# A change to a kernel

A Trainium2 kernel in Tile. Each change is traced through the code before it is run; then its result is given, and at the end why.

## The inputs

From the reference program:

~~~python
D_MODEL = 1024
BATCH = 1
SEQ = 256
DEPTH = 2
GRID_W = 64
CTX_LEN = 256
MIX_WIDTH = D_MODEL
N_BRANCH = 3
HEAD_DIM = 128
ATT_HEADS = MIX_WIDTH // HEAD_DIM
ATT_KV_HEADS = ATT_HEADS // 4
ATT_WIDTH = ATT_HEADS * HEAD_DIM
KV_WIDTH = ATT_KV_HEADS * HEAD_DIM
Q_BLOCK = 128
ROPE_THETA = 10000.0
HG_KDIM = 128
HG_HEADS = MIX_WIDTH // HG_KDIM
HG_VDIM = MIX_WIDTH // HG_HEADS
HG_KWIDTH = HG_HEADS * HG_KDIM
HG_VWIDTH = HG_HEADS * HG_VDIM
HG_CHUNK = 64
HG_MIN_F = 1e-6
HY_WIDTH = MIX_WIDTH
HY_ORDER = 2
HY_SHORT = 3
HY_BANDS = 16
HY_EMB = 1 + 2 * HY_BANDS
HY_FILTER_HIDDEN = 64
HY_FAST_DECAY = 0.3
HY_SLOW_DECAY = 1.5
HY_TARGET = 1e-2
HY_MIN_DECAY = math.log(HY_TARGET) / HY_SLOW_DECAY
HY_MAX_DECAY = math.log(HY_TARGET) / HY_FAST_DECAY
D_FF = 4 * D_MODEL
EPS = 1e-6
F32 = jnp.float32
IN_TOTAL = (ATT_WIDTH + 2 * KV_WIDTH + 3 * HG_KWIDTH + 2 * HG_VWIDTH
            + (HY_ORDER + 1) * HY_WIDTH + N_BRANCH * D_MODEL)
_first_inputs = setup_inputs
~~~

The reference program's inputs, by name, type and shape:

~~~text
x: float32 [1, 256, 1024]
c: float32 [1, 1024]
ctx: float32 [1, 256, 1024]
c_ctx: float32 [1024]
ada_w: float32 [2, 1024, 6144]
ada_b: float32 [2, 6144]
norm1_g: float32 [2, 1024]
norm2_g: float32 [2, 1024]
w_in: float32 [2, 1024, 12800]
q_norm_g: float32 [2, 128]
k_norm_g: float32 [2, 128]
hg_lb_raw: float32 [2, 2, 1024]
hg_norm_g: float32 [2, 128]
hy_short_w: float32 [2, 3, 3072]
hy_short_b: float32 [2, 3072]
hy_filt_w1: float32 [2, 33, 64]
hy_filt_b1: float32 [2, 64]
hy_filt_w2: float32 [2, 64, 64]
hy_filt_b2: float32 [2, 64]
hy_filt_w3: float32 [2, 64, 4096]
hy_freq: float32 [2, 2, 64]
hy_bias: float32 [2, 2, 1024]
w_branch: float32 [2, 3, 1024, 1024]
w_out: float32 [2, 1024, 1024]
w_mlp1: float32 [2, 1024, 4096]
w_mlp2: float32 [2, 4096, 1024]
~~~

## The kernel

This version passes the check below. Parts that the changes do not touch are left out, as marked.

~~~python
import heapq
import math
import re
from contextlib import ExitStack, contextmanager
from itertools import chain
from types import SimpleNamespace
import numpy as np
import concourse.bass as bass
import concourse.tile as tile
from concourse import mybir
from concourse.masks import make_identity
F32 = mybir.dt.float32
F32R = mybir.dt.float32r
U8 = mybir.dt.uint8
AF = mybir.ActivationFunctionType
ALU = mybir.AluOpType
AX = mybir.AxisListType
P = 128
D = 1024
KT = D // P
NL = 256
NC = 256
NT = NL + NC
DEPTH = 2
HEADS = 8
EPS = 1e-6
MIN_F = 1e-6
ATT_SCALE = P ** -0.5
C_Q, C_K, C_V = 0, 1024, 1280
C_HQ, C_HF, C_HB, C_HI, C_HG = 1536, 2560, 3584, 4608, 5632
C_HY = 6656
C_GT = 9728
PAR = {}
_off = 0
for _n, _w in (("n1g", 16), ("n2g", 16), ("qg", 2), ("kg", 2), ("lbraw", 32), ("hgn", 2),
               ("sw", 2 * 72), ("sb", 2 * 24), ("hb", 2 * 16), ("adab", 96)):
    PAR[_n] = (_off, _w)
    _off += _w
NPAR = _off
RING = 66
WBUF = 4
LOOK = 4
FIRST = 9
AHEAD = 2
MARGIN = 16
WINDOW = 400
GATE = 8
CAPS = {"ring": RING, "raw": WBUF, "whi": WBUF, "wlo": WBUF, "small": 32, "psum": 8}
class VT:
    __slots__ = ("name", "shape", "dt", "pool", "real", "slot", "left", "writer", "readers", "end", "live", "n")
    def __init__(self, name, shape, dt, pool):
        self.name, self.shape, self.dt, self.pool = name, tuple(shape), dt, pool
        self.real = self.slot = None
        self.left = 0
        self.writer, self.readers = None, []
        self.end = 0.0
        self.live = False
class View:
    __slots__ = ("vt", "path", "shape")
    def __init__(self, vt, path=(), shape=None):
        self.vt, self.path, self.shape = vt, path, tuple(shape if shape is not None else vt.shape)
    def __getitem__(self, idx):
        ix = idx if isinstance(idx, tuple) else (idx,)
        shp = []
        for i, n in enumerate(self.shape):
            if i >= len(ix):
                shp.append(n)
            elif isinstance(ix[i], slice):
                shp.append(len(range(*ix[i].indices(n))))
        return View(self.vt, self.path + (("getitem", idx),), shp)
    def rearrange(self, pat, **kw):
        l, r = (x.strip() for x in pat.split("->"))
        tok = lambda x: [g.strip("()").split() for g in re.findall(r"\([^)]*\)|\S+", x)]
        size = dict(kw)
        for g, n in zip(tok(l), self.shape):
            known = [size[a] for a in g if a in size]
            for a in g:
                if a not in size:
                    size[a] = n // int(np.prod(known)) if known else n
        return View(self.vt, self.path + (("rearrange", (pat, kw)),), [int(np.prod([size[a] for a in g])) for g in tok(r)])
    def unsqueeze(self, d):
        shp = list(self.shape)
        shp.insert(d, 1)
        return View(self.vt, self.path + (("unsqueeze", d),), shp)
    def to_broadcast(self, shape):
        return View(self.vt, self.path + (("to_broadcast", shape),), shape)
    def ap(self):
        a = self.vt.real
        for m, x in self.path:
            if m == "getitem":
                a = a[x]
            elif m == "rearrange":
                a = a.rearrange(x[0], **x[1])
            else:
                a = getattr(a, m)(x)
        return a
    def free(self):
        return int(np.prod(self.shape[1:]))
class Op:
    __slots__ = ("eng", "calls", "cost", "prio", "succ", "ndep", "ready", "allocs", "uses", "start", "fin", "seq", "lat")
ENGS = ("tensor", "vector", "scalar", "gpsimd", "sync")
PSUM_CAP = {"pd": 3, "pm": 6}
HELD_CAP = {"att": 2, "adaps": 1, "po": 2, "fsum": 1, "ss": 1}
class Plan:
    def __init__(self, tc):
        self.tc, self.nc = tc, tc.nc
        self.ops = []
        self.prio = 0.0
        self.dprio = None
        self.act_after = None
        self.gate = None
        self.wip = None
        self.group = None
        self.engines = {e: EngProxy(self, e) for e in ENGS}
    def cost(self, eng, m, outs, ins, kw):
        n = max([v.free() for v in outs] or [1])
        if eng == "tensor":
            o = outs[0]
            if m == "transpose":
                return 108.0
            if o.shape[0] <= 32:
                return n / 2.4
            f32r = ins[0].vt.dt == F32R
            return max(n, 128) / 2.4 + 1.0 if f32r else 4 * max(n, 64) / 2.4 + 4.0
        if eng == "vector":
# ... lines 126 to 134 left out
        if m == "dma_start":
            return 465.0 if eng == "sync" else 100.0
        if eng == "scalar":
            if m == "preload_act_table_set":
                return 1300.0
            x = sum(93 for k in ("scale", "bias", "accum_out") if isinstance(kw.get(k), View))
            return 93 + 0.84 * n + x
        if eng == "gpsimd":
            return 80 + (1.0 if m == "memset" else 2.33) * n
        return 465.0
    def record(self, eng, calls):
# ... lines 146 to 148 left out
        op.seq = len(self.ops)
        op.prio = self.prio if self.dprio is None or eng != "sync" else self.dprio
        op.lat = 0.0
        deps = set()
        seen = {}
        for m, a, kw in calls:
            outs, ins = [], []
            for k, v in list(enumerate(a)) + list(kw.items()):
                if isinstance(v, View):
                    (outs if k in ("out", "accum_out", "ap", 0) else ins).append(v)
            op.cost += self.cost(eng, m, outs, ins, kw)
            if eng == "sync" or m == "dma_start":
                sz = max((v.free() * v.shape[0] * 4 for v in outs + ins), default=0)
                op.lat = sz / 330.0
# ... lines 163 to 182 left out
        if eng == "scalar" and self.act_after is not None:
            deps.add(self.act_after)
        if self.gate is not None and (eng == "sync" or op.allocs):
            deps.add(self.gate)
        if self.wip is not None and op.allocs:
# ... lines 188 to 195 left out
    def schedule(self, caps, margin, window):
        SEM = 200.0
        lat = {(a, b): 140.0 for a in ENGS for b in ENGS}
        for e in ENGS:
            lat["tensor", e], lat[e, "tensor"], lat[e, "gpsimd"], lat["gpsimd", e] = 210.0, 280.0, 200.0, 140.0
        wait = {e: [] for e in ENGS}
        rdy = {e: [] for e in ENGS}
# ... lines 203 to 218 left out
        def can(o, t):
            far = rank[o] - front > window
            for vt in o.allocs:
# ... lines 222 to 234 left out
                if not av:
                    return None
                if far and key == "ring" and len(av) <= margin:
                    return None
                t = max(t, av[0][0])
# ... lines 240 to 328 left out
    def issue(self, order, alloc):
        for o in order:
            for vt in o.allocs:
                if vt.real is None:
                    alloc(vt)
            eng = getattr(self.nc, o.eng)
            for m, a, kw in o.calls:
                res = lambda v: v.ap() if isinstance(v, View) else v
                getattr(eng, m)(*[res(v) for v in a], **{k: res(v) for k, v in kw.items()})
class EngProxy:
    def __init__(self, plan, eng):
        self.plan, self.eng = plan, eng
    def __getattr__(self, m):
        def call(*a, **kw):
            p = self.plan
            if p.group is not None:
                p.group.append((m, a, kw))
                return None
            return p.record(self.eng, [(m, a, kw)])
        return call
class Job:
    def __init__(self, src, rhs, n, evac, kind="fm", pre=None, fill=1.0):
        self.src, self.rhs, self.n, self.evac = src, rhs, n, evac
        self.kind, self.pre, self.fill = kind, pre, fill
        self.raw = self.hi = self.lo = None
class Kern:
    def __init__(self, tc, ins, out, es, dbg=None):
        self.tc, self.ins, self.out = tc, ins, out
# ... lines 357 to 364 left out
        mk = lambda name, **kw: es.enter_context(tc.tile_pool(name=name, bufs=1, **kw))
# ... lines 366 to 369 left out
    def nm(self, s):
        self.uid += 1
        return f"{s}_{self.uid}"
    def alloc(self, vt):
        if vt.pool in ("pd", "pm"):
            vt.real = self.psum.tile(list(vt.shape), vt.dt, tag=f"bank{vt.slot}", name=vt.name)
        else:
            vt.real = self.slots.tile(list(vt.shape), vt.dt, tag=f"{vt.pool}{vt.slot}", name=vt.name)
    def V(self, shape, s, dt, pool):
        return View(VT(self.nm(s), shape, dt, pool))
    def T(self, s="t", dt=F32):
        return self.V([P, 512], s, dt, "ring")
    def R(self, s="r"):
        return self.T(s, F32R)
    def PM(self, s="pm"):
        return self.V([P, 512], s, F32, "pm")
    def PD(self, s="pd"):
        return self.V([P, 512], s, F32, "pd")
    def S(self, shape, s="s", dt=F32):
        return self.V(shape, s, dt, "small")
    def fixed(self, real, shape, name, dt):
        vt = VT(name, shape, dt, "const")
        vt.real = real
        return View(vt)
    def C(self, shape, name, dt=F32):
        return self.fixed(self.cpool.tile(shape, dt, tag=name, name=name), shape, name, dt)
    def DR(self, shape, name):
        return self.fixed(self.dpool.tile(shape, F32, name=name), shape, name, F32)
    def mm3(self, ps, w, x, start, stop, skip=False):
        kw = {"skip_group_check": True} if skip else {}
        mm = self.nc.tensor.matmul
        outer, self.plan.group = self.plan.group, []
        mm(ps, lhsT=w[0], rhs=x[0], start=start, stop=False, **kw)
        mm(ps, lhsT=w[0], rhs=x[1], start=False, stop=False, **kw)
        mm(ps, lhsT=w[1], rhs=x[0], start=False, stop=stop, **kw)
        g, self.plan.group = self.plan.group, outer
        if outer is not None:
            outer += g
            return None
        return self.plan.record("tensor", g)
    @contextmanager
    def together(self):
        self.plan.group = []
        yield
        g, self.plan.group = self.plan.group, None
        self.plan.record("tensor", g)
    def mmt(self, ps, x, w, start, stop):
        mm = self.nc.tensor.matmul
        self.plan.group = []
        mm(ps, lhsT=x[0], rhs=w[0], start=start, stop=False, skip_group_check=True)
        mm(ps, lhsT=x[1], rhs=w[0], start=False, stop=False, skip_group_check=True)
        mm(ps, lhsT=x[0], rhs=w[1], start=False, stop=stop, skip_group_check=True)
        g, self.plan.group = self.plan.group, None
        return self.plan.record("tensor", g)
    def split(self, src, hi, lo, pool_lo=False, vec_hi=False):
        if vec_hi:
            self.nc.vector.tensor_copy(hi, src)
        else:
            self.nc.scalar.copy(hi, src)
        (self.nc.gpsimd if pool_lo else self.nc.vector).tensor_tensor(out=lo, in0=src, in1=hi, op=ALU.subtract)
    def load_const(self, name, shape, split=False, q=None):
        q = q or self.nc.sync
        ap = self.ins[name]
        if not split:
# ... lines 434 to 444 left out
    def dump(self, name, ap):
        if name in self.dbg:
            self.nc.sync.dma_start(out=self.dbg[name], in_=ap)
    def spawn(self, gen, line=None, depth=2):
        self.plan.prio = self.cur * 1000.0 + 500.0
        hist = self.lines.setdefault(line, [])
        if line and len(hist) >= depth:
            self.plan.wip = hist[-depth]
        for _ in gen:
            pass
        self.plan.wip = None
        hist.append(self.plan.ops[-1])
    def fill(self, gen, j0, j1, steps):
        self.fillers.append([gen, j0, j1, steps, 0])
    def run_fillers(self, i):
        self.plan.prio = i * 1000.0 + 700.0
        for f in list(self.fillers):
            gen, j0, j1, steps, did = f
            want = steps * (i - j0 + 1) / (j1 - j0) if i < j1 else 1e9
            while f[4] < want:
                f[4] += 1
                try:
                    next(gen)
                except StopIteration:
                    self.fillers.remove(f)
                    break
    def run_jobs(self):
        heads = []
        for i, j in enumerate(self.jobs):
            self.cur = i
            if i >= 3:
                self.plan.gate = heads[i - 3]
            if j.pre:
                self.plan.prio = (i - 2) * 1000.0
                j.pre()
            self.plan.prio = (i - LOOK) * 1000.0
            gate = self.plan.gate
            self.plan.gate = heads[max(0, i - GATE)] if heads else None
            raw, hi, lo = (self.V([P, 1024], n, dt, n) for n, dt in (("raw", F32), ("whi", F32R), ("wlo", F32R)))
            self.nc.sync.dma_start(out=raw, in_=j.src)
            self.split(raw, hi, lo)
            self.plan.gate = gate
            rhs = j.rhs()
            self.plan.prio = i * 1000.0
            head = None
            if j.kind == "fm":
                ps = self.PD()
                w = [t.rearrange("p (k c) -> p k c", k=8) for t in (hi, lo)]
                for k in range(8):
                    o = self.mm3(ps[:, :j.n], [t[:, k, :] for t in w], [t[:, :j.n] for t in rhs[k]], k == 0, k == 7)
                    head = head or o
                res = ps[:, :j.n]
            else:
                half, acc = j.half, j.acc
                if half == 0:
                    acc["ps"] = [self.PD("pdt") for _ in range(j.n // 256)]
                w = [t.rearrange("p (k c) -> p k c", k=4) for t in (hi, lo)]
                for b, ps in enumerate(acc["ps"]):
                    for c in range(2):
                        tk = slice((2 * b + c) * P, (2 * b + c + 1) * P)
                        for k in range(4):
                            xh, xl = rhs[half * 4 + k]
                            o = self.mmt(ps[:, c * 256:(c + 1) * 256], (xh[:, tk], xl[:, tk]), [t[:, k, :] for t in w],
                                         half == 0 and k == 0 and c == 0, half == 1 and k == 3 and c == 1)
                            head = head or o
                res = acc["ps"] if half == 1 else None
            heads.append(head)
            if res is not None:
                self.plan.prio = (i - 3) * 1000.0
                j.evac(res)
            self.run_fillers(i)
        self.plan.gate = None
    def tm_jobs(self, srcs, rhs, n, evac, **kw):
        acc = {}
        for h in range(2):
            j = Job(srcs[h], rhs, n, evac, kind="tm", **kw)
            j.half, j.acc = h, acc
            self.jobs.append(j)
    def fm(self, src, rhs, n, evac, **kw):
        self.jobs.append(Job(src, rhs, n, evac, **kw))
    def setup(self):
        nc, ins = self.nc, self.ins
        self.ident = self.C([P, P], "ident")
        make_identity(self.rnc, self.ident.vt.real)
        self.ones = self.C([P, P], "ones")
        nc.vector.memset(self.ones, 1.0 / 128.0)
        self.ones1 = self.C([P, 1], "ones1")
        nc.vector.memset(self.ones1, 1.0)
        self.eps = self.C([P, 1], "epsc")
        nc.vector.memset(self.eps, EPS)
        self.par = self.load_const("par", [P, NPAR])
    def late_consts(self):
        nc, ins = self.nc, self.ins
        self.rot = self.load_const("rot", [P, P])
        self.cos = self.load_const("ropec", [P, NL])
        self.sin = self.load_const("ropes", [P, NL])
        self.rmask = self.C([P, 512], "rmask")
        nc.vector.memset(self.rmask, 1.0)
        nc.vector.memset(self.rmask.rearrange("p (c t) -> p c t", t=P)[:, :, 0:1], 0.0)
        self.masks = self.C([P, 6, P], "masks", U8)
        for i in range(2):
            t = self.T("mskf")
            nc.sync.dma_start(out=t[:, :3 * P], in_=ins["masks"][:, i * 3 * P:(i + 1) * 3 * P])
            nc.vector.tensor_copy(self.masks[:, i * 3:(i + 1) * 3, :], t[:, :3 * P].rearrange("p (m x) -> p m x", m=3))
    def pv(self, name, i, w=1):
        o, tot = PAR[name]
        return self.par[:, o + i:o + i + w]
    def ada_prep(self):
        nc = self.nc
        cv = self.C([P, 16], "cv")
        nc.sync.dma_start(out=cv, in_=self.ins["cvec"])
        sg = self.S([P, 16], "csg")
        self.early = [nc.scalar.activation(out=sg, in_=cv, func=AF.Sigmoid)]
        self.cs = self.C([P, 8, 32], "cs")
        nc.vector.memset(self.cs, 0.0)
        nc.vector.tensor_tensor(out=self.cs[:, :, 0:2], in0=cv.rearrange("p (k v) -> p k v", v=2),
                                in1=sg.rearrange("p (k v) -> p k v", v=2), op=ALU.mult)
        self.modb = [[self.C([P, 16, 2], f"mod{l}_{b}") for b in range(3)] for l in range(DEPTH)]
        self.amod = [[self.C([P, 8, 2], f"amod{l}_{w}") for w in range(2)] for l in range(DEPTH)]
    def modsl(self, l, c, n):
        return self.modb[l][c // 16][:, c % 16:c % 16 + n, :]
    def ada_bank(self, l, b, wide=True):
        nc = self.nc
        ps = self.PM("adaps")
        for k in range(8):
            ws = []
            for j in range(0, 4, 2 if wide else 1):
                n = 1024 if wide else 512
                w = self.V([P, n], "adaw", F32, "raw" if wide else "ring")
                c0 = (4 * b + j) * 512
                nc.sync.dma_start(out=w, in_=self.ins["ada_w"][l, k * P:(k + 1) * P, c0:c0 + n])
                ws += [w[:, i:i + 512] for i in range(0, n, 512)]
            with self.together():
                for j in range(4):
                    nc.tensor.matmul(ps[32 * j:32 * j + 32, :], lhsT=self.cs[:, k, :], rhs=ws[j], start=k == 0, stop=k == 7)
            yield 100
        sb = self.T("adas")
        nc.scalar.copy(sb, ps)
        pt = self.PM("adat")
        for c in range(4):
            nc.tensor.transpose(pt[:, c * P:(c + 1) * P], sb[:, c * P:(c + 1) * P], self.ident)
        o = PAR["adab"][0] + l * 48 + b * 16
        nc.vector.tensor_tensor(
            out=self.modb[l][b].rearrange("p (j c) v -> p c j v", c=4),
            in0=pt.rearrange("p (c j u) -> p c j u", c=4, u=32)[:, :, :, 0:2],
            in1=self.par[:, o:o + 16].rearrange("p (j c) -> p c j", c=4).unsqueeze(3).to_broadcast([P, 4, 4, 2]),
            op=ALU.add)
        for which, chunk, g in ((0, 8, "n1g"), (1, 32, "n2g")):
            if chunk // 16 == b:
                nc.vector.scalar_tensor_tensor(
                    out=self.amod[l][which], in0=self.modsl(l, chunk, 8), scalar=1.0,
                    in1=self.pv(g, l * 8, 8).unsqueeze(2).to_broadcast([P, 8, 2]), op0=ALU.add, op1=ALU.mult)
        yield 600
    def norm_acc(self, m, xt, n):
        nc = self.nc
        sq = self.T("sq")[:, :n]
        nc.scalar.activation(out=sq, in_=xt, func=AF.Square, scale=1.0 / math.sqrt(8.0))
        if m == 0:
            self.sqa = sq
        elif m < 7:
            nc.gpsimd.tensor_tensor(out=self.sqa, in0=self.sqa, in1=sq, op=ALU.add)
        else:
            self.ss = self.PM("ss")
            nc.tensor.matmul(self.ss[:, :n], lhsT=self.ones, rhs=self.sqa, start=True, stop=False)
            nc.tensor.matmul(self.ss[:, :n], lhsT=self.ones, rhs=sq, start=False, stop=True)
    def rstd(self, ps, n, newton=True):
        nc = self.nc
        r = self.T("rstd")[:, :n]
        nc.scalar.activation(out=r, in_=ps, func=AF.Ln, bias=self.eps)
        nc.scalar.activation(out=r, in_=r, func=AF.Exp, scale=-0.5)
        if newton:
            t = self.T("nwt")[:, :n]
            nc.vector.tensor_tensor(out=t, in0=r, in1=r, op=ALU.mult)
            nc.vector.scalar_tensor_tensor(out=t, in0=ps, scalar=EPS, in1=t, op0=ALU.add, op1=ALU.mult)
            nc.vector.tensor_scalar(out=t, in0=t, scalar1=-0.5, scalar2=1.5, op0=ALU.mult, op1=ALU.add)
            nc.vector.tensor_tensor(out=r, in0=r, in1=t, op=ALU.mult)
        return r
    def norm_apply(self, l, which, x, n):
        nc = self.nc
        r = self.rstd(self.ss[:, :n], n)
        A = self.amod[l][which]
        B = self.modsl(l, which * 24, 8)
        h = []
        for k in range(8):
            y = self.T("y")[:, :n]
            nc.vector.tensor_tensor(out=y, in0=x[k], in1=r, op=ALU.mult)
            for v in range(n // 256):
                sl = slice(v * 256, (v + 1) * 256)
                if k % 2 == 0:
                    nc.scalar.activation(out=y[:, sl], in_=y[:, sl], func=AF.Identity,
                                         scale=A[:, k, v:v + 1], bias=B[:, k, v:v + 1])
                else:
                    nc.vector.tensor_scalar(out=y[:, sl], in0=y[:, sl], scalar1=A[:, k, v:v + 1],
                                            scalar2=B[:, k, v:v + 1], op0=ALU.mult, op1=ALU.add)
            hi, lo = self.R("hhi"), self.R("hlo")
            self.split(y, hi[:, :n], lo[:, :n], pool_lo=(k % 2 == 1))
            h.append((hi, lo))
        self.h = h
    def filter_tiles(self):
        self.hd = [[[self.DR([P, 1024], f"hd{l}_{o}_{b}") for b in range(4)] for o in range(2)] for l in range(DEPTH)]
        self.fr = [self.C([P, 16], f"fr{l}") for l in range(DEPTH)]
    def filter_consts(self):
        self.dft = self.load_const("dft", [P, 4 * P], split=True)
        yield 0
        self.idft = self.load_const("idft", [P, 4 * NL], split=True)
        yield 0
    def sine(self, ps, bcol, fcol, rows):
        nc = self.nc
# ... lines 653 to 658 left out
        nc.vector.tensor_scalar(out=t, in0=t, scalar1=magic, scalar2=None, op0=ALU.subtract)
        c1 = 6.28125
        c2 = float(np.float32(2 * math.pi - c1))
        nc.vector.scalar_tensor_tensor(out=a, in0=t, scalar=-c1, in1=a, op0=ALU.mult, op1=ALU.add)
        nc.vector.scalar_tensor_tensor(out=a, in0=t, scalar=-c2, in1=a, op0=ALU.mult, op1=ALU.add)
        nc.vector.tensor_scalar(out=a, in0=a, scalar1=3.1415925, scalar2=-3.1415925, op0=ALU.min, op1=ALU.max)
# ... lines 665 to 667 left out
    def filters_mlp(self, l):
        nc, ins = self.nc, self.ins
        w12 = self.T("w12")
        nc.sync.dma_start(out=w12[:, :452], in_=ins["fmlp"][l])
        zt = w12[:, 196:452]
        ps = self.PM("f1")
        nc.tensor.matmul(ps[:64, :256], lhsT=w12[:33, 0:64], rhs=zt[:33, :256], start=True, stop=True)
        h1 = self.sine(ps[:64, :256], w12[:64, 192:193], w12[:64, 193:194], 64)
        ps = self.PM("f2")
        nc.tensor.matmul(ps[:, :256], lhsT=w12[:64, 64:192], rhs=h1, start=True, stop=True)
        h2 = self.sine(ps[:, :256], w12[:, 194:195], w12[:, 195:196], P)
        keep = self.C([P, 256], f"h2_{l}", F32R)
        nc.vector.tensor_copy(keep, h2)
        nc.vector.tensor_tensor(out=keep[64:, :], in0=h2[64:, :], in1=keep[64:, :], op=ALU.subtract)
        return keep
    def filters_main(self, l, h2):
        nc, ins = self.nc, self.ins
        sums = self.PM("fsum")
        fc = []
        for half in range(2):
            t, hi, lo = self.T("fct"), self.R("fch"), self.R("fcl")
            nc.sync.dma_start(out=t, in_=ins["fcos"][:, half].rearrange("p k x -> p (k x)"))
            self.split(t, hi, lo)
            fc.append((hi, lo))
        for cq in range(4):
            win = []
            for dr in range(2):
                t = self.T("win")
                nc.sync.dma_start(out=t, in_=ins["window"][cq, dr])
                win.append(t)
            for o in range(2):
                w3, w3h, w3l = self.T("w3"), self.R("w3h"), self.R("w3l")
                nc.sync.dma_start(out=w3, in_=ins["hy_filt_w3"][l, cq, o])
                self.split(w3, w3h, w3l)
                fb = []
                for dr in range(2):
                    ps = self.PM("fps")
                    for half in range(2):
                        for i, w in enumerate((w3h, w3l)):
                            nc.tensor.matmul(ps[:, half * 256:(half + 1) * 256], lhsT=h2[:, half * P:(half + 1) * P],
                                             rhs=w[:, dr * 256:(dr + 1) * 256], start=i == 0, stop=i == 1)
                    t = self.T("ffb")
                    nc.vector.tensor_tensor(out=t, in0=ps, in1=win[dr], op=ALU.mult)
                    fb.append(t)
                s, d = self.T("fs"), self.T("fd")
                nc.gpsimd.tensor_tensor(out=s, in0=fb[0], in1=fb[1], op=ALU.add)
                nc.gpsimd.tensor_tensor(out=d, in0=fb[0], in1=fb[1], op=ALU.subtract)
                for t in fb:
                    nc.scalar.activation(out=t, in_=t, func=AF.Abs)
                nc.vector.tensor_tensor(out=fb[0], in0=fb[0], in1=fb[1], op=ALU.add)
                nc.gpsimd.tensor_tensor(out=fb[0][:, :256], in0=fb[0][:, :256], in1=fb[0][:, 256:], op=ALU.add)
                sd = []
                for t in (s, d):
                    hi, lo = self.R("fsh"), self.R("fsl")
                    self.split(t, hi, lo)
                    sd.append((hi, lo))
                with self.together():
                    for c in range(2):
                        i = o * 8 + cq * 2 + c
                        nc.tensor.matmul(sums[:, i:i + 1], lhsT=fb[0][:, c * P:(c + 1) * P], rhs=self.ones1, start=True, stop=True)
                for kind in range(2):
                    ps = self.PM("fh")
                    for par in range(2):
                        for half in range(2):
                            fs = slice(kind * 256 + par * P, kind * 256 + (par + 1) * P)
                            self.mm3(ps[:, par * 256:(par + 1) * 256], [t[:, fs] for t in fc[half]],
                                     [t[:, half * 256:(half + 1) * 256] for t in sd[kind]], half == 0, half == 1)
                    t = self.T("fhs")
                    nc.scalar.copy(t, ps)
                    nc.scalar.dma_start(out=self.hd[l][o][cq][:, kind * 512:(kind + 1) * 512], in_=t)
                yield 0
        tmp = self.S([P, 16], "frt")
        nc.vector.tensor_scalar(out=tmp, in0=sums[:, 0:16], scalar1=EPS, scalar2=None, op0=ALU.add)
        nc.vector.reciprocal(out=self.fr[l], in_=tmp)
    def softplus_parts(self, z, n):
        nc = self.nc
        t = self.T("sp")[:, :n]
        nc.scalar.activation(out=t, in_=z, func=AF.Abs)
        nc.scalar.activation(out=t, in_=t, func=AF.Exp, scale=-1.0)
        nc.scalar.activation(out=t, in_=t, func=AF.Ln, bias=1.0)
        nc.vector.scalar_tensor_tensor(out=t, in0=z, scalar=0.0, in1=t, op0=ALU.min, op1=ALU.subtract)
        return t
    def hg_lower(self):
        nc = self.nc
        r = self.par[:, PAR["lbraw"][0]:PAR["lbraw"][0] + 32].rearrange("p (l x) -> p l x", l=2)
        mx = self.S([P, 16], "lbm")
        e = self.S([P, 2, 16], "lbe")
# ... lines 755 to 766 left out
        nc.vector.tensor_scalar(out=self.olb, in0=self.lb, scalar1=-1.0, scalar2=1.0, op0=ALU.mult, op1=ALU.add)
    def hg_z(self, l, dr, hd, z):
        nc = self.nc
        ls = self.softplus_parts(z, 512)
# ... lines 771 to 775 left out
        else:
            i = dr * 8 + hd
            nc.scalar.activation(out=ls, in_=ls, func=AF.Exp)
            nc.vector.tensor_scalar(out=ls, in0=ls, scalar1=self.olb[:, i:i + 1], scalar2=self.lb[:, i:i + 1],
# ... lines 780 to 784 left out
    def hg_scan(self, l, hd, st, nq, outs):
        nc = self.nc
        V, A, G, PE = nc.vector, nc.scalar, nc.gpsimd, nc.tensor
# ... lines 788 to 792 left out
        V.tensor_tensor_scan(out=cf, data0=self.rmask, data1=lf, initial=0.0, op0=ALU.mult, op1=ALU.add)
        V.tensor_tensor_scan(out=cb[:, ::-1], data0=self.rmask, data1=lb_[:, ::-1], initial=0.0, op0=ALU.mult, op1=ALU.add)
        yield 1200
        ch = lambda t: t.rearrange("p (c t) -> p c t", t=P)
        dec, kht = [], []
        for d, (c_, k_, last) in enumerate(((cf, kf, P - 1), (cb, kb, 0))):
# ... lines 799 to 908 left out
        V.scalar_tensor_tensor(out=o[:, :nq], in0=po[:, :nq], scalar=self.pv("hgn", l), in1=sil[:, :nq], op0=ALU.mult, op1=ALU.mult)
        V.tensor_tensor(out=o[:, :nq], in0=o[:, :nq], in1=r, op=ALU.mult)
        self.dump(f"hg{l}_{hd}", o)
        yield 1300
    def hgrn_jobs(self, l, nq):
# ... lines 914 to 918 left out
        for pr in range(4):
            vt = {}
            def ev_v(pss, vt=vt):
                vt[0], vt[1] = self.T("v0"), self.T("v1")
                nc.scalar.copy(vt[0], pss[0])
                nc.scalar.copy(vt[1], pss[1])
            self.tm_jobs(wk(l, "tm", C_HI + pr * 256), rhs, 512, ev_v)
            for hd in (2 * pr, 2 * pr + 1):
                st[hd] = {"v": vt}
                def ev_z(z, hd=hd, dr=0):
                    s = st[hd]
                    s["kf" if dr == 0 else "kb"], s["lf" if dr == 0 else "lb"] = self.hg_z(l, dr, hd, z)
                def ev_q(z, hd=hd):
                    t = self.T("hq")
                    nc.scalar.copy(t[:, :nq], z)
                    st[hd]["q"] = t
                def ev_g(z, hd=hd):
                    t = self.softplus_parts(z, nq)
                    nc.scalar.activation(out=t, in_=t, func=AF.Exp)
                    nc.vector.tensor_tensor(out=t, in0=t, in1=z, op=ALU.mult)
                    st[hd]["sil"] = t
                    self.hg[hd] = self.T("hgo")
                    self.spawn(self.hg_scan(l, hd, st[hd], nq, self.hg), "hg", 3)
# ... lines 942 to 945 left out
    def hyena_unit(self, l, segs, u, outs):
        nc = self.nc
        V, A, G, PE = nc.vector, nc.scalar, nc.gpsimd, nc.tensor
# ... lines 949 to 952 left out
        c0 = segs[0][0]
# ... lines 954 to 1023 left out
    def hyena_jobs(self, l, nq):
# ... lines 1025 to 1028 left out
        for c in range(8):
# ... lines 1030 to 1033 left out
            for name, j in (("v", 2), ("x1", 0), ("x2", 1)):
                def ev(z, c=c, name=name, j=j, pr=pr, base=base):
                    ck = j * 8 + c
                    w = lambda i: self.pv("sw", l * 72 + i * 24 + ck)
                    if base == 0:
                        us[pr][name] = self.T("hyu")
                    t = us[pr][name][:, base:base + nq]
                    nc.scalar.activation(out=t, in_=z, func=AF.Identity, scale=w(1), bias=self.pv("sb", l * 24 + ck))
                    t3 = t.rearrange("p (s t) -> p s t", s=ns)
                    z3 = z.rearrange("p (s t) -> p s t", s=ns)
# ... lines 1044 to 1054 left out
    def rope_norm(self, raw, n, g, newton, outs):
        nc = self.nc
        V, A, G, PE = nc.vector, nc.scalar, nc.gpsimd, nc.tensor
        sq = self.T("qsq")[:, :n]
        A.activation(out=sq, in_=raw[:, :n], func=AF.Square)
        ps = self.PM("qss")
        PE.matmul(ps[:, :n], lhsT=self.ones, rhs=sq, start=True, stop=True)
        V.tensor_scalar(out=raw[:, :n], in0=raw[:, :n], scalar1=g, scalar2=None, op0=ALU.mult)
        pr = self.PM("qrot")
        PE.matmul(pr[:, :NL], lhsT=self.rot, rhs=raw[:, :NL], start=True, stop=True)
        r = self.rstd(ps[:, :n], n, newton=newton)
        t = self.T("qt")
        V.tensor_tensor(out=t[:, :NL], in0=pr[:, :NL], in1=self.sin, op=ALU.mult)
        G.tensor_tensor(out=raw[:, :NL], in0=raw[:, :NL], in1=self.cos, op=ALU.mult)
        G.tensor_tensor(out=raw[:, :NL], in0=raw[:, :NL], in1=t[:, :NL], op=ALU.add)
        V.tensor_tensor(out=raw[:, :n], in0=raw[:, :n], in1=r, op=ALU.mult)
        self.split(raw[:, :n], outs[0][:, :n], outs[1][:, :n])
        yield 2600
    def att_block(self, l, grp, qb, qs, ks, vs):
        nc = self.nc
        V, A, G, PE = nc.vector, nc.scalar, nc.gpsimd, nc.tensor
# ... lines 1076 to 1079 left out
        for i in range(4):
            q = qs[grp * 4 + i]
            qsl = [t[:, qb * P:(qb + 1) * P] for t in q]
            ps = self.PM("sco")
            self.mm3(ps[:, :nk], qsl, [t[:, k0:k0 + nk] for t in ks[grp]], True, True)
            mx = self.S([P, 1], "mx")
            V.tensor_reduce(out=mx, in_=ps[:, :nk], axis=AX.X, op=ALU.max)
            V.tensor_scalar(out=mx, in0=mx, scalar1=-ATT_SCALE, scalar2=None, op0=ALU.mult)
            pt = self.T("p")
            sm = self.S([P, 1], "sm")
            A.activation(out=pt[:, :nk], in_=ps[:, :nk], func=AF.Exp, scale=ATT_SCALE, bias=mx, accum_out=sm)
            V.reciprocal(out=sm, in_=sm)
            V.tensor_scalar(out=pt[:, :nk], in0=pt[:, :nk], scalar1=sm, scalar2=None, op0=ALU.mult)
            ps_.append(pt)
            yield 1200 if lat else 700
        po = self.PM("att")
        for j in range(nkt):
            pp = self.PM("ptr")
            with self.together():
                for i in range(4):
                    PE.transpose(pp[:, i * P:(i + 1) * P], ps_[i][:, j * P:(j + 1) * P], self.ident)
            th, tl = self.R("pth"), self.R("ptl")
            self.split(pp, th, tl)
            sc = k0 // P + j
            v = [t[sc // 2][:, (sc % 2) * 256 + grp * P:(sc % 2) * 256 + (grp + 1) * P] for t in vs]
            self.mm3(po, v, (th, tl), j == 0, j == nkt - 1)
            yield 600
        for i in range(4):
            nc.scalar.copy(self.att[grp * 4 + i][:, qb * P:(qb + 1) * P], po[:, i * P:(i + 1) * P])
        yield 100
        if qb == nqb_last(l):
            for i in range(4):
                self.dump(f"att{l}_{grp * 4 + i}", self.att[grp * 4 + i])
    def att_jobs(self, l, nq):
# ... lines 1114 to 1118 left out
        for g in range(2):
            def ev_k(z, g=g):
                t = self.T("kraw")
                nc.scalar.copy(t, z)
                ks[g] = (self.R("khi"), self.R("klo"))
                self.spawn(self.rope_norm(t, 512, self.pv("kg", l), True, ks[g]))
            self.fm(self.win_src(l, "fm", C_K + g * P), rhs, 512, ev_k)
        def ev_v(pss):
            for b in range(2):
                vs[0][b], vs[1][b] = self.R("avh"), self.R("avl")
                self.split(pss[b], vs[0][b], vs[1][b])
        self.tm_jobs(self.win_src(l, "tm", C_V), rhs, 512, ev_v)
        for hd in range(8):
            def ev_q(z, hd=hd):
                t = self.T("qraw")
                nc.scalar.copy(t[:, :nq], z)
                qs[hd] = (self.R("qhi"), self.R("qlo"))
                self.att[hd] = self.T("atto")
                self.spawn(self.rope_norm(t, nq, self.pv("qg", l), False, qs[hd]))
                if hd % 4 == 3:
                    for qb in range(nq // P):
                        self.spawn(self.att_block(l, hd // 4, qb, qs, ks, vs), "att", 2)
            self.fm(self.win_src(l, "fm", C_Q + hd * P), rhs, nq, ev_q)
    def sigmoid(self, z, n):
        t = self.softplus_parts(z, n)
        self.nc.scalar.activation(out=t, in_=t, func=AF.Exp)
        return t
    def merge_jobs(self, l, nq, which):
        nc = self.nc
        gates = {}
# ... lines 1149 to 1151 left out
            def split_act(br=br):
                pass
                acts[br] = []
                t = (self.att, self.hg, self.hy)[br]
                for k in range(8):
                    hi, lo = self.R("ahi"), self.R("alo")
                    self.split(t[k][:, :nq], hi[:, :nq], lo[:, :nq], pool_lo=(k % 2 == 1))
                    acts[br].append((hi, lo))
            def ev_g(z, br=br, m=0):
                gates[br, m] = self.sigmoid(z, nq)
            def ev_b(z, br=br, m=0, bi=bi):
                g = gates[br, m]
                nc.vector.tensor_tensor(out=g, in0=g, in1=z, op=ALU.mult)
                if bi == 0:
                    self.mrg[m] = g
                else:
                    nc.gpsimd.tensor_tensor(out=self.mrg[m], in0=self.mrg[m], in1=g, op=ALU.add)
                if bi == 2:
                    hi, lo = self.R("mhi"), self.R("mlo")
                    self.split(self.mrg[m], hi[:, :nq], lo[:, :nq])
                    self.mact[m] = (hi, lo)
# ... lines 1173 to 1183 left out
    def resid(self, l, m, ps, ga, nq, xsrc, xdst, extra=None):
        nc = self.nc
        xo = self.T("xold")
        nc.sync.dma_start(out=xo[:, :nq], in_=xsrc[m][:, :nq])
        if extra is not None:
            nc.vector.tensor_tensor(out=extra, in0=extra, in1=ps, op=ALU.add)
            ps = extra
        xn = self.T("xnew")
        for v in range(nq // 256):
            sl = slice(v * 256, (v + 1) * 256)
            nc.vector.scalar_tensor_tensor(out=xn[:, sl], in0=ps[:, sl], scalar=self.modsl(l, ga * 8 + m, 1)[:, 0, v:v + 1],
                                           in1=xo[:, sl], op0=ALU.mult, op1=ALU.add)
        nc.sync.dma_start(out=xdst[m][:, :nq], in_=xn[:, :nq])
        return xn
    def out_jobs(self, l, nq, xsrc, xdst):
        def pre():
            self.x = {}
        for m in range(8):
            def ev(z, m=m):
                xn = self.resid(l, m, z, 2, nq, xsrc, xdst)
                self.x[m] = xn[:, :nq]
                self.norm_acc(m, xn[:, :nq], nq)
            self.fm(self.ins["w_out"][l, m], lambda: [self.mact[k] for k in range(8)], nq, ev, pre=pre if m == 0 else None)
    def mlp_jobs(self, l, nq, xsrc, xdst, nxt):
        nc = self.nc
        acts, acc = {}, {}
        def pre():
            self.norm_apply(l, 1, self.x, nq)
        def w1(lo_, hi_):
            for qd, m in [(i // 8, i % 8) for i in range(lo_, hi_)]:
                def ev(z, m=m, qd=qd):
                    t = self.T("relu")[:, :nq]
                    nc.scalar.activation(out=t, in_=z, func=AF.Relu)
                    nc.vector.tensor_tensor(out=t, in0=t, in1=t, op=ALU.mult)
                    hi, lo = self.R("ghi"), self.R("glo")
                    self.split(t, hi[:, :nq], lo[:, :nq], pool_lo=(m % 2 == 1))
                    acts[qd, m] = (hi, lo)
                self.fm(self.ins["w_mlp1"][l, qd * 8 + m], lambda: self.h, nq, ev, pre=pre if (qd, m) == (0, 0) else None)
        def w2(qd):
            for m in range(8):
                def ev(z, m=m):
                    if qd == 0:
                        acc[m] = self.T("macc")[:, :nq]
                        nc.scalar.copy(acc[m], z)
                    elif qd < 3:
                        nc.vector.tensor_tensor(out=acc[m], in0=acc[m], in1=z, op=ALU.add)
                    else:
                        if m == 0:
                            self.x = {}
                        xn = self.resid(l, m, z, 5, nq, xsrc, xdst, extra=acc[m])
                        if nxt:
                            self.x[m] = xn[:, :nq]
                            self.norm_acc(m, xn[:, :nq], nq)
                self.fm(self.ins["w_mlp2"][l, qd, m], lambda: [acts[qd, k] for k in range(8)], nq, ev)
        w1(0, 8 + AHEAD)
        for qd in range(4):
            w2(qd)
            if qd < 3:
                w1(8 * (qd + 1) + AHEAD, min(8 * (qd + 2) + AHEAD, 32))
    def win_src(self, l, kind, col):
        if kind == "fm":
            return self.ins["w_in"][l, col // P]
        return [self.ins["w_tm"][l, {C_V: 0}.get(col, 1 + (col - C_HI) // 256), h] for h in range(2)]
    def build(self):
        nc = self.nc
        pl = self.plan
        pl.prio = -9e6
        self.setup()
        self.ada_prep()
        h2 = [self.filters_mlp(l) for l in range(DEPTH)]
        pre = nc.scalar.preload_act_table_set("natural_log_exp_and_others")
        for i in self.early:
            i.succ.append(pre)
            pre.ndep += 1
        pl.act_after = pre
        self.xd = [[self.DR([P, 512], f"xd{i}_{m}") for m in range(8)] for i in range(3)]
        self.filter_tiles()
        filt, ada = self.filters_main(0, h2[0]), self.ada_bank(0, 0, wide=False)
        for i in range(FIRST):
            pl.dprio, pl.prio = -7e6, -4e5
            next(filt, None)
        self.x = {}
        pl.dprio, pl.prio = -6e6, -8e6
        for m in range(8):
            t = self.T("x0")
            nc.sync.dma_start(out=t, in_=self.ins["xT"][m])
            self.x[m] = t
            self.norm_acc(m, t, 512)
        pl.dprio, pl.prio = -5e6, -7e6
        for _ in ada:
            pass
        for _ in range(9 - FIRST):
            pl.dprio, pl.prio = -4e6, -4e5
            next(filt, None)
        pl.dprio = None
        pl.prio = -6e5
        self.hg_lower()
        self.late_consts()
        pl.prio = -5e5
        self.norm_apply(0, 0, self.x, 512)
        self.fill(self.filter_consts(), 8, 20, 8)
        self.fill(chain(self.ada_bank(0, 1), self.ada_bank(0, 2)), 40, 96, 20)
        self.mact, self.mrg = {}, {}
        xd = self.xd
        xsrcs = [self.ins["xT"], xd[0], xd[1], xd[2]]
        for l in range(DEPTH):
            nq = 512 if l == 0 else 256
            last = l == DEPTH - 1
            self.hgrn_jobs(l, nq)
            if l > 0:
                first = [j for j in self.jobs if j.kind == "tm"][-8]
                def pre(l=l):
                    pass
                    self.norm_apply(l, 0, self.x, 512)
                first.pre = pre
            self.hyena_jobs(l, nq)
            self.att_jobs(l, nq)
            self.merge_jobs(l, nq, None)
            self.out_jobs(l, nq, xsrcs[2 * l], xd[2 * l])
            mark = len(self.jobs)
            dst = self.out if last else xd[1]
            self.mlp_jobs(l, nq, xd[2 * l], dst, not last)
            if not last:
                n = len(self.jobs)
                self.fill(self.ada_bank(l + 1, 0), mark + 4, n - 12, 10)
                self.fill(self.filters_main(l + 1, h2[l + 1]), mark + 2, n - 4, 10)
                self.fill(chain(self.ada_bank(l + 1, 1), self.ada_bank(l + 1, 2)), n, n + 64, 20)
        self.run_jobs()
        order = self.plan.schedule(CAPS, MARGIN, WINDOW)
        self.plan.issue(order, self.alloc)
def nqb_last(l):
    return 3 if l == 0 else 1
def body(tc, ins, out, dbg=None):
    with ExitStack() as es:
        es.enter_context(tc.manual_schedule())
        Kern(tc, ins, out, es, dbg).build()
def _consts():
    f64 = np.float64
    c = {}
    n = NL
    t = np.arange(n, dtype=f64)
    m = np.arange(256)
    order = np.concatenate([m[0::2], m[1::2]])
    om = np.pi * (order + 0.5) / 256.0
    ph = om[:, None] * (t[None, :] + 0.5)
    plus, minus = np.cos(ph) + np.sin(ph), np.cos(ph) - np.sin(ph)
    grp = [plus[:128], minus[:128], plus[128:], minus[128:]]
    c["dft"] = np.concatenate([g[:, :128].T for g in grp], axis=1)
    c["idft"] = np.concatenate([g / 512.0 for g in grp], axis=1)
    tau = om[None, :] * t[:, None]
    fc = np.stack([np.cos(tau), -np.sin(tau)])
    c["fcos"] = fc.reshape(2, 2, 128, 256).transpose(2, 1, 0, 3)
    tl = np.linspace(0.0, 1.0, n, dtype=np.float32)[:, None]
    w = np.float32(2.0 * math.pi / n) * np.arange(n, dtype=np.float32)[:, None]
    f = np.linspace(1e-4, 15, 16, dtype=np.float32)[None, :]
    c["zfeat"] = np.concatenate([tl, np.cos(f * w), -np.sin(f * w)], axis=-1).T
    lo, hi = math.log(1e-2) / 1.5, math.log(1e-2) / 0.3
    deltas = np.abs(np.linspace(lo, hi, D, dtype=np.float32))
    win = np.exp(-tl * deltas)
    w0b = win[:128].copy()
    w0b[0] = 0.0
    c["window"] = np.stack([np.stack([win[:128], win[128:]]), np.stack([w0b, win[128:]])]).reshape(2, 2, P, 4, 256).transpose(3, 0, 2, 1, 4).reshape(4, 2, P, 512)
    inv = (10000.0 ** (-np.arange(0, 64, 2, dtype=np.float32) / 64)).astype(np.float32)
    row = np.repeat(np.arange(4), 64).astype(np.float32)
    col = np.tile(np.arange(64), 4).astype(np.float32)
    ar, ac = row[:, None] * inv, col[:, None] * inv
    ang = np.concatenate([ar, ar, ac, ac], axis=-1)
    c["ropec"], c["ropes"] = np.cos(ang).T, np.sin(ang).T
    rot = np.zeros((P, P))
    for b in (0, 64):
        for i in range(32):
            rot[b + i + 32, b + i] = -1.0
            rot[b + i, b + i + 32] = 1.0
    c["rot"] = rot
    c = {k: np.ascontiguousarray(v, dtype=np.float32) for k, v in c.items()}
    s, tt = np.meshgrid(np.arange(P), np.arange(P), indexing="ij")
    same = lambda b: s // b == tt // b
    c["masks"] = np.stack([same(64), same(32), same(16), same(8) & (s < tt), same(8) & (s > tt), s == tt],
                          axis=1).astype(np.float32).reshape(P, 6 * P)
    return c
def layout(inp):
    a = {k: np.asarray(v) for k, v in inp.items()}
    d = _consts()
    pc = lambda v: v.reshape(v.shape[:-1] + (-1, P))
    xt = np.concatenate([a["x"][0], a["ctx"][0]], axis=0)
    d["xT"] = xt.T.reshape(KT, P, NT)
    d["cvec"] = np.stack([a["c"][0], a["c_ctx"]], axis=-1).reshape(KT, P, 2).transpose(1, 0, 2).reshape(P, 16)
    d["ada_w"] = a["ada_w"]
    tile_w = lambda w: w.reshape(DEPTH, KT, P, -1, P).transpose(0, 3, 2, 1, 4).reshape(DEPTH, -1, P, KT * P)
    d["w_in"] = tile_w(a["w_in"])
    cols = np.concatenate([a["w_in"][:, :, C_V:C_V + 256], a["w_in"][:, :, C_HI:C_HI + 1024]], axis=2)
    d["w_tm"] = cols.reshape(DEPTH, 2, 4, P, 5, 256).transpose(0, 4, 1, 3, 2, 5).reshape(DEPTH, 5, 2, P, 1024)
    d["w_branch"] = np.stack([tile_w(a["w_branch"][:, b]) for b in range(3)], axis=1)
    d["w_out"] = tile_w(a["w_out"])
    d["w_mlp1"] = tile_w(a["w_mlp1"])
    d["w_mlp2"] = np.stack([tile_w(a["w_mlp2"][:, q * D:(q + 1) * D]) for q in range(4)], axis=1)
    fv = np.stack([a["hy_filt_b1"], a["hy_freq"][:, 0], a["hy_filt_b2"], a["hy_freq"][:, 1]], axis=-1)
    fm = np.zeros((DEPTH, P, 452), np.float32)
    fm[:, :33, 0:64] = a["hy_filt_w1"]
    fm[:, :64, 64:128] = fm[:, :64, 128:192] = a["hy_filt_w2"]
    fm[:, :64, 192:196] = fm[:, 64:, 192:196] = fv
    fm[:, :33, 196:452] = d.pop("zfeat")
    d["fmlp"] = fm
    w3 = a["hy_filt_w3"].reshape(DEPTH, 64, 2, 2, 4, 256).transpose(0, 4, 2, 1, 3, 5).reshape(DEPTH, 4, 2, 64, 512)
    d["hy_filt_w3"] = np.concatenate([w3, w3], axis=3)
    par = np.zeros((P, NPAR), np.float32)
    def put(name, v):
        o, w = PAR[name]
        par[:, o:o + w] = v.reshape(w, P).T
    for name, key in (("n1g", "norm1_g"), ("n2g", "norm2_g"), ("qg", "q_norm_g"), ("kg", "k_norm_g"),
                      ("lbraw", "hg_lb_raw"), ("hgn", "hg_norm_g"), ("sw", "hy_short_w"), ("sb", "hy_short_b"),
                      ("hb", "hy_bias"), ("adab", "ada_b")):
        put(name, a[key])
    d["par"] = par
    return {k: np.ascontiguousarray(v) for k, v in d.items()}
def kernel(**inputs):
    import concourse.bacc as _bacc
    from concourse.bass_utils import run_bass_kernel_spmd as _run
    nc = _bacc.Bacc("TRN2", target_bir_lowering=False, num_devices=1)
    arrays, aps = {}, {}
    for name, a in layout(inputs).items():
        arrays[f"in_{name}"] = a
        aps[name] = nc.dram_tensor(f"in_{name}", a.shape, mybir.dt.from_np(a.dtype), kind="ExternalInput").ap()
    out = nc.dram_tensor("out_0", (KT, P, NL), F32, kind="ExternalOutput").ap()
    with tile.TileContext(nc) as tc:
        body(tc, aps, out)
    r = _run(nc, [arrays], core_ids=[0])
    got = r.results[0]["out_0"]
    return np.ascontiguousarray(got.reshape(D, NL).T).reshape(1, NL, D)
~~~

## The check

Each version is built for the chip and then run in the instruction-level simulator with its race detector on. The run must end, and the outputs must be finite and agree with the reference within bounds. A version can fail by a data race, a semaphore race, a deadlock, NaN or inf, wrong values, a read of memory that it has not written, or a refusal by the build. The simulator fills memory that was never written with NaN and refuses most reads of bytes that still belong to an earlier tile. Tile gives a tile its slot at its first write; tiles of one tag take their slots in the order in which the code first writes them, while other ready work may be reordered; a deadlock over slots is found when the kernel is built.

## Change 1, to the kernel above

~~~diff
--- before.py
+++ after.py
@@ -12,6 +12,7 @@
 F32 = mybir.dt.float32
 F32R = mybir.dt.float32r
 U8 = mybir.dt.uint8
+BF16 = mybir.dt.bfloat16
 AF = mybir.ActivationFunctionType
 ALU = mybir.AluOpType
 AX = mybir.AxisListType
@@ -37,7 +38,7 @@
     PAR[_n] = (_off, _w)
     _off += _w
 NPAR = _off
-RING = 66
+RING = 62
 WBUF = 4
 LOOK = 4
 FIRST = 9
@@ -563,6 +564,36 @@
         self.amod = [[self.C([P, 8, 2], f"amod{l}_{w}") for w in range(2)] for l in range(DEPTH)]
     def modsl(self, l, c, n):
         return self.modb[l][c // 16][:, c % 16:c % 16 + n, :]
+    def ada_rows(self):
+        nc = self.nc
+        pt = self.PM("cst")
+        t = self.S([P, 16], "csv")
+        nc.vector.tensor_copy(t.rearrange("p (v k) -> p k v", k=8), self.cs[:, :, 0:2])
+        nc.tensor.transpose(pt[:16, :P], t, self.ident)
+        t = self.T("csr")
+        nc.scalar.copy(t[:16, :P], pt[:16, :P])
+        dr = self.DR([16, P], "crow")
+        nc.sync.dma_start(out=dr, in_=t[:16, :P])
+        self.crow = self.C([P, 2, D], "crowb")
+        nc.sync.dma_start(out=self.crow.rearrange("p v x -> p (v x)"),
+                          in_=dr.rearrange("r x -> (r x)").unsqueeze(0).to_broadcast([P, 2 * D]))
+    def ada_vec(self, l, c0, c1):
+        nc = self.nc
+        for ch in range(c0, c1):
+            w = self.V([P, D], "adav", F32, "raw")
+            nc.sync.dma_start(out=w, in_=self.ins[f"ada_t{l}"][ch - (16 if l == 0 else 0)])
+            o = PAR["adab"][0] + l * 48 + ch
+            m = self.modb[l][ch // 16][:, ch % 16, :]
+            for v in range(2):
+                junk = self.V([P, D], "junk", BF16, "ring")
+                nc.vector.scalar_tensor_tensor(out=junk, in0=w, scalar=1.0, in1=self.crow[:, v, :], op0=ALU.mult, op1=ALU.mult,
+                                               accum_out=m[:, v:v + 1])
+            nc.vector.tensor_scalar(out=m, in0=m, scalar1=self.par[:, o:o + 1], scalar2=None, op0=ALU.add)
+            for which, chunk, g in ((0, 8, "n1g"), (1, 32, "n2g")):
+                if chunk <= ch < chunk + 8:
+                    nc.vector.tensor_scalar(out=self.amod[l][which][:, ch - chunk, :], in0=m, scalar1=1.0,
+                                            scalar2=self.pv(g, l * 8 + ch - chunk), op0=ALU.add, op1=ALU.mult)
+            yield
     def ada_bank(self, l, b, wide=True):
         nc = self.nc
         ps = self.PM("adaps")
@@ -1250,6 +1281,7 @@
         pl.prio = -9e6
         self.setup()
         self.ada_prep()
+        self.ada_rows()
         h2 = [self.filters_mlp(l) for l in range(DEPTH)]
         pre = nc.scalar.preload_act_table_set("natural_log_exp_and_others")
         for i in self.early:
@@ -1282,7 +1314,7 @@
         pl.prio = -5e5
         self.norm_apply(0, 0, self.x, 512)
         self.fill(self.filter_consts(), 8, 20, 8)
-        self.fill(chain(self.ada_bank(0, 1), self.ada_bank(0, 2)), 40, 96, 20)
+        self.fill(self.ada_vec(0, 16, 40), 84, 126, 25)
         self.mact, self.mrg = {}, {}
         xd = self.xd
         xsrcs = [self.ins["xT"], xd[0], xd[1], xd[2]]
@@ -1303,11 +1335,13 @@
             mark = len(self.jobs)
             dst = self.out if last else xd[1]
             self.mlp_jobs(l, nq, xd[2 * l], dst, not last)
+            if last:
+                self.fill(self.ada_vec(1, 40, 48), mark, mark + 48, 9)
             if not last:
                 n = len(self.jobs)
-                self.fill(self.ada_bank(l + 1, 0), mark + 4, n - 12, 10)
+                self.fill(self.ada_vec(0, 40, 48), mark + 4, n - 20, 9)
+                self.fill(self.ada_vec(1, 0, 40), mark + 4, n - 8, 41)
                 self.fill(self.filters_main(l + 1, h2[l + 1]), mark + 2, n - 4, 10)
-                self.fill(chain(self.ada_bank(l + 1, 1), self.ada_bank(l + 1, 2)), n, n + 64, 20)
         self.run_jobs()
         order = self.plan.schedule(CAPS, MARGIN, WINDOW)
         self.plan.issue(order, self.alloc)
@@ -1368,7 +1402,9 @@
     xt = np.concatenate([a["x"][0], a["ctx"][0]], axis=0)
     d["xT"] = xt.T.reshape(KT, P, NT)
     d["cvec"] = np.stack([a["c"][0], a["c_ctx"]], axis=-1).reshape(KT, P, 2).transpose(1, 0, 2).reshape(P, 16)
-    d["ada_w"] = a["ada_w"]
+    d["ada_w"] = a["ada_w"][:1, :, :2048]
+    wt = a["ada_w"].transpose(0, 2, 1).reshape(DEPTH * 48, P, D)
+    d["ada_t0"], d["ada_t1"] = wt[16:48], wt[48:]
     tile_w = lambda w: w.reshape(DEPTH, KT, P, -1, P).transpose(0, 3, 2, 1, 4).reshape(DEPTH, -1, P, KT * P)
     d["w_in"] = tile_w(a["w_in"])
     cols = np.concatenate([a["w_in"][:, :, C_V:C_V + 256], a["w_in"][:, :, C_HI:C_HI + 1024]], axis=2)
~~~

### Trace

1. The diff, hunk by hunk.
 - `BF16` is a new dtype name.
 - `RING` goes from 66 to 62; `CAPS["ring"]` follows.
 - `ada_rows` is new: PSUM tile "cst" (pool "pm"), small tile "csv", ring tile "csr", DRAM tile "crow" [16,128], constant "crowb" [128,2,1024] fp32.
 - `ada_vec` is new: tag "raw" weight tile, bf16 `junk` in tag "ring", `accum_out` into `modb`, bias add, `amod`.
 - `build` calls `ada_rows` after `ada_prep`.
 - Fillers: `ada_bank(0,1)` and `(0,2)` become `ada_vec(0,16,40)` over jobs 84 to 126; `ada_vec(0,40,48)`, `ada_vec(1,0,40)` and `ada_vec(1,40,48)` are added; the layer 1 `ada_bank` calls go.
 - `layout`: `ada_w` is cut to [1,1024,2048]; `ada_t0` [32,128,1024] and `ada_t1` [48,128,1024] are added.

2. Space. Four ring slots of 512 fp32 give back 4 × 2048 = 8192 B per partition. `crowb` takes 2 × 1024 × 4 = 8192 B. The balance is zero. "csv" is [128,16] fp32, 64 B, in a "small" slot; `csg` and `frt` already have that shape, so no slot maximum grows. `junk` is [128,1024] bf16 = 2048 B, the ring slot's size. The sum stays where it was.

3. Does `ada_rows` transpose to the right rows? `cs` is [128,8,32]; `self.cs[:, :, 0:2]` is [128, k=8, v=2]. The output is `t.rearrange("p (v k) -> p k v", k=8)`, shape [128,8,2], so column v*8+k holds cs[k,v]. `View.rearrange` computes v = 16//8 = 2, and the real access pattern is a permuted one with strides 1 and 8, ordinary for VectorE. The transpose writes `pt[:16,:P]` with row v*8+k, column p. The in-SBUF operand has 128 partitions and 16 columns, identity [128,128], output [16,128]: legal. DRAM "crow" row r = v*8+k, so the flat index is v*1024 + k*128 + p. That is the vector c_v indexed by model dimension k*128+p, given `cvec` reshaped (KT,P,2) and transposed to p,k,v. `crowb[p,v,d]` = c_v[d] on every partition. The values are right.

4. Is the DRAM round trip ordered? `dr` is a `View` made by `DR` through `fixed`, so writer and readers pass through `record`, and Tile tracks the pool tile as it does for `hd` and `xd`. The Trainium skill's DMA page says two DMAs on one queue are not ordered without a completion wait; Tile generates that wait from the write-then-read dependency on the DRAM tile. The source view is `dr.rearrange("r x -> (r x)")`, then `unsqueeze(0)`, then `to_broadcast([P, 2*D])`. Shapes by `View`: [2048], [1,2048], [128,2048]. In the `rearrange` tokenizer, the left side "r x" yields [["r"],["x"]] and the right side one group, product 16*128 = 2048. The DMA source repeats through a zero step, which the same skill page allows for a source. The destination is [128,2048] by "p v x -> p (v x)". Counts match: 128×2048 each. `to_broadcast` and `unsqueeze` are called on the real access pattern by `View.ap`; the `DR` real is a pool tile, whose first path step is `rearrange`, which yields an access pattern.

5. Scheduling of `ada_rows`. `pl.prio` is -9e6 and `dprio` None there. "cst" is one of the pm tiles (PSUM_CAP 6). `self.plan.gate` and `act_after` are None. Its scalar copy comes before `preload`; only `early` gets an explicit edge to it. A copy sits in every table set, by the ScalarE page, so it needs no set of its own. No hazard there.

6. Does `ada_vec` index correctly? First: l=0, ch=16, `ada_t0[0]`. wt row block: `ada_w.transpose(0,2,1)` is [2,6144,1024], reshaped to [96,128,1024]; block l*48+ch. `wt[16:48]` index ch-16, right; ch=47 gives 31, the last. For l=1 `wt[48:]` index ch-0, 0 to 47, right. So partition p of block ch holds the weights of output ch*128+p. The sum over d of w[p,d]*c_v[d] is mod[ch*128+p, v]. `modb[l][ch//16][:, ch%16, :]` is [128,2]; does `ada_bank` use the same layout? It writes "p (j c) v" with in1 `par` column o + j*4+c, bank row j*512+c*128+p, hence the chunk is 4j+c: same. `m` is a nested view, [128,2], and `m[:, v:v+1]` [128,1].

7. Is the instruction legal? `scalar_tensor_tensor` with in0 fp32 [128,1024], in1 `crow[:, v, :]` [128,1024], out bf16 and an `accum_out`. The sum adds op1's result over the free axis; whether the accumulation happens before the bf16 rounding depends on the datapath, which is fp32 internally, and the accumulator is written to an fp32 tile. `junk` being bf16 rounds only a discarded output. Could the builder's low-precision check object? It concerns accumulating into a low-precision destination; here the accumulating destination `m[:, v:v+1]` is fp32. All operands start at partition 0, so the quadrant clause is not met.

8. Does the ring tag accept bf16 [128,1024]? `slots.tile(shape, dt, tag="ring{slot}")` sizes a slot to the largest; 2048 B equals the fp32 [128,512]. F32R tiles share it already. `junk` is written and never read; its release follows the writer. Lines of `record` and `schedule` that count uses are partly left out, though `kw` "out" and "accum_out" are both classed as outs by `k in ("out", "accum_out", "ap", 0)`, so the dependency on `modb` is recorded.

9. Are the modulation values written before the first read, in record order? Layer 0 reads: chunks 0-15 by `ada_bank(0,0)`, drained before `norm_apply`. Job counts, layer 0: hgrn about 4×(2+2×4)=40, hyena 24 for 512 wide, att 2+2+8=12, total 76; merge 3×16=48, so out starts at 124. Chunks 16-23 are read at job 124 on. The filler runs 25 steps over 84 to 126: at i=124 it has done 25×41/42 = 24.4, so 25 calls; by i=123, 24 × … = 23.8, so 24. Chunk 16-23 done by about job 97. Chunks 24-39 are needed at `norm_apply` in the mlp pre, job 132: done at 126. Chunks 40-47 at the w2 quarter 3 evac, the last 8 jobs, n-8 on; the filler ends by n-20.

10. Layer 1: chunks 0-15 are first read in `first.pre` for a tm job at or after n; the filler finishes by n-8. Chunks 16-39 finish there too. Chunks 40-47 for l=1: mark to mark+48, with the last w2(3) starting at mark+56. `run_fillers` runs after evac, still early enough.

11. Does a deadlock arise over "raw"? `raw` has 4 slots shared by jobs and `ada_vec`; each `ada_vec` weight is released after two VectorE reads. Those depend only on `crow` and the load, so no cycle forms. `crow` is at -9e6, long before.

12. Forecast: values and order close everywhere. The riskiest access is the broadcast read of `crow` from DRAM, closed by the tracked `dr` view written one line before. The remaining doubt is the builder's acceptance of the `accum_out` form and the reduced ring within left-out `schedule`.

Verdict before the run: it passes the check (chance of passing: 80 in 100).

### Result

The version passed the check.

## Why change 1 passed

A near version read memory that it had not written, or went out of bounds:

~~~text
RuntimeError: Attempt to read data for sbuf tensor amod0_1_86 (id: 20) accessed memory that's uninitialized
~~~

From that version to this one:

~~~diff
--- before.py
+++ after.py
@@ -590,9 +590,9 @@
                                                accum_out=m[:, v:v + 1])
             nc.vector.tensor_scalar(out=m, in0=m, scalar1=self.par[:, o:o + 1], scalar2=None, op0=ALU.add)
-            yield 0
             for which, chunk, g in ((0, 8, "n1g"), (1, 32, "n2g")):
                 if chunk <= ch < chunk + 8:
                     nc.vector.tensor_scalar(out=self.amod[l][which][:, ch - chunk, :], in0=m, scalar1=1.0,
                                             scalar2=self.pv(g, l * 8 + ch - chunk), op0=ALU.add, op1=ALU.mult)
+            yield
     def ada_bank(self, l, b, wide=True):
         nc = self.nc
@@ -1315,5 +1315,5 @@
         self.norm_apply(0, 0, self.x, 512)
         self.fill(self.filter_consts(), 8, 20, 8)
-        self.fill(self.ada_vec(0, 16, 40), 90, 134, 25)
+        self.fill(self.ada_vec(0, 16, 40), 84, 126, 25)
         self.mact, self.mrg = {}, {}
         xd = self.xd
~~~

The place most easily broken is `norm_apply(0, 1, ...)`, run from the mlp `pre`, which reads all eight columns of `amod[0][1]`, chunks 32 to 39. By the trace's count (40+24+12+48+8; some lines left out) that pre belongs to job 132, and `j.pre()` runs before that job's `run_fillers(i)`.

In this version the bare `yield` follows the `amod` write, so 24 calls finish all 24 chunks. With `84, 126, 25`, `want` after job 122 is 25×39/42 = 23.2, so 24 calls are made: everything is recorded by job 122, ahead of the read at job 132.

In the near version `yield 0` stood between the bias add and the `amod` write. With `90, 134, 25`, `want` after job 131 is 25×42/44 = 23.9, again 24 calls, but the 24th stopped in chunk 39 with column 7 of `amod` unwritten. The 25th came after the read was recorded. The message names `amod0_1`, which fits; the column is inferred. By these counts either changed hunk alone would suffice (not run). The rule comes from the code and the message: a write follows the earlier recorded reads of its tile, so a writer recorded after its reader cannot supply it.

On a chip. No chip run of this version is shown, and a pass in the simulator leaves that open.

The trace in hindsight. The forecast was right. Step 9 decided it, by counting filler calls against jobs, though it never treated the place of `yield` inside a chunk, which together with the filler's job range is what separates the near version.

Step 9 has loose counts. "done at 126": 24 calls, all 24 chunks, are made by job 122. "24 × …" should be 25×40/42. "about job 97": the eighth call falls at job 95, where 25×12/42 = 7.1.

Step 11 is false where it says that the two VectorE reads "depend only on `crow` and the load": each also allocates `junk`, so it needs a free ring slot, and `record` adds the `gate` edge because `op.allocs` is not empty. Step 2's "no slot maximum grows" is not shown either, since each "small" slot is a tag of its own and the code that picks the slot is left out.

Its job totals rest partly on left-out lines of `hgrn_jobs`, `hyena_jobs` and `merge_jobs`; the near version's message agrees with job 132. The pass settles, for the build and simulator, the `accum_out` form, the broadcast read of `crow` and the ring of 62.

To carry over. When a filler generator is moved or rescaled, count its calls up to the job whose `pre` reads the result, and check which writes stand before the `yield` that the last call reaches.
